# A change to a kernel

A Trainium2 kernel in raw Bass. Each change is traced through the code before it is run; then its result is given, and at the end why.

## The inputs

From the reference program:

~~~python
D_MODEL = 1024
BATCH = 1
SEQ = 256
DEPTH = 2
D_MIX = D_MODEL
HEAD_DIM = 64
A_HEADS = 6
A_DIM = A_HEADS * HEAD_DIM
IDX_HEADS = 4
IDX_DIM = 64
TOPK_MAX = 256
Q_BLOCK = 128
B_HEADS = 6
B_DK = 64
B_DV = 64
B_DIM = B_HEADS * B_DV
HGRN_CHUNK = 64
C_GROUPS = 4
C_DIM = D_MIX - A_DIM - B_DIM
C_GROUP_DIM = C_DIM // C_GROUPS
C_CHUNK = 128
ROPE_THETA = 10000.0
F_DENSE = 2816
N_EXPERTS = 8
TOP_K = 2
F_EXPERT = 3584
N_DENSE = (DEPTH + 1) // 2
N_MOE = DEPTH // 2
EPS = 1e-6
IN_WIDTHS = (A_DIM, HEAD_DIM, HEAD_DIM, IDX_HEADS * IDX_DIM, IDX_DIM, IDX_HEADS, B_HEADS * B_DK, B_HEADS * B_DK, B_HEADS * B_DV, B_HEADS * B_DV, 2 * C_DIM)
IN_DIM = sum(IN_WIDTHS)
NSA_HEADS = 6
NSA_KV_GROUPS = 2
NSA_REP = NSA_HEADS // NSA_KV_GROUPS
N_BRANCH = 3
CMP_LEN = 32
CMP_STRIDE = 16
CMP_HIDDEN = 2 * HEAD_DIM
SEL_BLOCK = 64
SEL_TOP_N = 16
WINDOW = 512
NSA_Q_BLOCK = 32
MLA_HEADS = 5
MLA_Q_RANK = 256
MLA_KV_RANK = 128
MLA_NOPE_DIM = 64
MLA_ROPE_DIM = 32
MLA_V_DIM = 64
def setup_inputs(seed=0):
    out = dict(first_inputs(seed))
    for name, value in second_inputs(seed + 1).items():
        if name != "x":
            out[name + "_2"] = value
    return out
def setup_inputs(seed=0):
    import zlib
    import numpy as np
    out = dict(_drawn_inputs(seed))
    spreads = {}
    factors = {'hgrn_out_norm': 5.238,
     'gmlp_vnorm_g': 7.005,
     'gmlp_vnorm_b': 5.12,
     'gmlp_b_s': 7.888,
     'ln1_gain_2': 2.981,
     'cmp_pos_k_2': 8.0,
     'cmp_pos_v_2': 11.847,
     'mla_q_norm_2': 8.0,
     'mla_kv_norm_2': 8.0,
     'ret_gn_gain_2': 6.437,
     'ln2_gain_2': 4.414}
    for name, (base, spread) in spreads.items():
        noise = np.random.default_rng([zlib.crc32(name.encode()), seed]).standard_normal(out[name].shape)
        drawn = base * np.exp(spread * noise) if base else spread * noise
        out[name] = __import__('jax').numpy.asarray(drawn.astype(out[name].dtype))
    for name, factor in factors.items():
        out[name] = (out[name] * factor).astype(out[name].dtype)
    return out
~~~

## The kernel

This version passes the check below. Parts that the changes do not touch are left out, as marked.

~~~python
from contextlib import ExitStack
import numpy as np
import concourse.bass as bass
from concourse import mybir
F32 = mybir.dt.float32
I32 = mybir.dt.int32
ALU = mybir.AluOpType
ACT = mybir.ActivationFunctionType
AX = mybir.AxisListType.X
P = 128
S = 256
D = 1024
KD = D // P
DEPTH = 2
HD = 64
# ... lines 16 to 21 left out
C = 16
NB = S // C
NCMP = 15
CONST = {}
def constants():
    parts = []
    eye = np.eye(P, dtype=np.float32)
    row = np.arange(P)[:, None]
    col = np.arange(P)[None, :]
    def add(name, a):
        a = np.asarray(a, np.float32)
        a = a.reshape(a.shape[0], -1)
        if a.shape[0] < P:
            a = np.concatenate([a, np.zeros((P - a.shape[0], a.shape[1]), np.float32)])
        CONST[name] = (sum(x.shape[1] for x in parts), a.shape[1])
        parts.append(a)
# ... lines 38 to 54 left out
    def rates(theta, dim, heads, at, width=P):
# ... lines 56 to 71 left out
    for h in range(5):
        g = np.log(1.0 - 2.0 ** (-5.0 - h))
        j = np.arange(P)[:, None]
        i = np.arange(S)[None, :]
        decay[:, h, :S] = np.where(i >= j, np.exp(np.maximum(i - j, 0) * g), 0.0)
# ... lines 77 to 82 stand in the diff
CONSTS = constants()
DECAY = CONST.pop("decay")
VEC, VEC_LOADS = {}, []
def vector_rows():
    at = [0, 0, 0]
    for tile, name, rows in ((0, "c", 8), (0, "g_norm_mix", 16), (0, "g_norm_ffn", 16), (0, "g_final", 8),
                             (0, "ln1_gain_2", 16), (0, "ln2_gain_2", 16), (0, "final_gain_2", 8),
                             (0, "mla_q_norm_2", 4), (0, "mla_kv_norm_2", 2), (0, "hgrn_lb_logits", 6),
                             (1, "b_ada", 96), (2, "cmp_pos_k_2", 32), (2, "cmp_pos_v_2", 32)):
# ... lines 92 to 94 left out
    for name, rows in (("onorm", 2), ("ret_gain", 6)):
# ... lines 96 to 108 left out
def stream_items():
    before = [("ada", 0, i) for i in range(4)]
    experts, after = [], []
# ... lines 112 to 123 stand in the diff
                out += [("gate", g), ("up", g)]
# ... lines 125 to 135 left out
    for layer in range(DEPTH):
# ... lines 137 to 155 left out
    def up(self, engine, *name):
        self.last[engine] = self.last.get(engine, 0) + 1
        if name:
            assert (engine, *name) not in self.names, name
            self.names[(engine, *name)] = self.last[engine]
        return 1
    def at(self, engine, *name):
        if self.known is None:
            return 1
        return self.known[(engine, *name)]
    def now(self, engine):
        return self.last[engine]
def program(nc, given, out, known, stop=None, dumps=None):
    count = Counts(known)
    up, at, now = count.up, count.at, count.now
    with ExitStack() as ctx:
        def sb(name, shape, dt=F32):
            return ctx.enter_context(nc.sbuf_tensor(name, shape, dt))
        def sem(name):
            return ctx.enter_context(nc.semaphore(name))
        ring = sb("ring", [P, SLOTS, SLOT])
        const = sb("const", list(CONSTS.shape))
        vec_rows = sb("vec_rows", [P, 3, P])
# ... lines 179 to 182 left out
        cond = sb("cond", [P, KD])
# ... lines 184 to 188 left out
        SCR = sb("scratch", [P, 13200])
        acc = ctx.enter_context(nc.psum_tensor("acc", [P, 4, 512], F32))
        wrk = ctx.enter_context(nc.psum_tensor("wrk", [P, 4, 512], F32))
        def K(name):
            o, n = CONST[name]
            return const[:, o:o + n]
# ... lines 195 to 209 left out
        params_landed = sem("params_landed")
        landed = [sem(f"landed{i}") for i in range(SLOTS)]
        freed_by_pe = sem("freed_by_pe")
        freed_by_dve = sem("freed_by_dve")
        pe_done, act_done = sem("pe_done"), sem("act_done")
        dve_done, pool_done = sem("dve_done"), sem("pool_done")
# ... lines 216 to 239 left out
                counts["up"] += ffn_groups(width)[item[-1]][1] // P
# ... lines 241 to 342 left out
        pos = SCR[:, 6800:6800 + 2 * S].bitcast(I32).rearrange("p (b t) -> p b t", b=2)
# ... lines 344 to 349 left out
        REST = slice(2 * P, CONSTS.shape[1])
        x_landed, c_landed, rest_landed = sem("x_landed"), sem("c_landed"), sem("rest_landed")
        vec_loads = [(vec_rows[r:r + rows, t, :], flat_rows(g[name])) for name, t, r, rows in VEC_LOADS if name != "c"]
# ... lines 353 to 361 left out
        block = ctx.enter_context(nc.Block())
        stops = {}
        def body_sync(sp):
# ... lines 365 to 374 left out
            if stop is None:
                sources = {"egate": g["moe_w_gate"], "eup": g["moe_w_up"], "edown": g["moe_w_down"]}
                groups = ffn_groups(F_EXPERT)
                with sp.Fori(0, NE) as e:
                    for i, item in enumerate(EXPERTS):
# ... lines 380 to 388 left out
                        src = sources[item[0]][0][e]
# ... lines 390 to 400 left out
        accv = acc[:, :, :].rearrange("p b (h t) -> p (b h) t", t=S)
        T0, T1 = slice(0, P), slice(P, S)
        ident, ones, headsum = K("ident"), K("ones"), K("headsum")
        rstd = mixT[:, 0, :]
        def settle(eng, name, s):
            eng.wait_ge(s, now(name))
        ang = carve(SCR, 7312, 4, S)
        turns = carve(SCR, 8336, 4, S)
        fpos = carve(SCR, 9360, 2, S)
# ... lines 410 to 431 stand in the diff
        def start_pe(pe):
# ... lines 433 to 435 left out
            for k in range(KD):
# ... lines 437 to 442 stand in the diff
            mm.then_inc(pe_done, up("pe", "vec"))
        def start_dve(dve):
            dve.memset(mixT[:, 7, :], 0.0).then_inc(dve_done, up("dve"))
            dve.memset(vec_rows[:, :, :], 0.0).then_inc(dve_done, up("dve", "rows cleared"))
# ... lines 447 to 453 stand in the diff
            dve.tensor_tensor(stat[:, 3:6], a0, stat[:, 0:3], ALU.subtract).then_inc(dve_done, up("dve"))
# ... lines 455 to 464 left out
# ... lines 465 to 470 stand in the diff
            for i, (b, rate) in enumerate(((0, "rate64"), (1, "rate64"), (1, "rate16"), (1, "rate32"))):
                dve.tensor_scalar(ang[:, i, :], fpos[:, b, :], K(rate), None, ALU.mult).then_inc(dve_done, up("dve"))
            settle(dve, "dve", dve_done)
            dve.tensor_scalar(turns, ang, float(1 / (2 * np.pi)), ROUND, ALU.mult, ALU.add).then_inc(dve_done, up("dve"))
# ... lines 475 to 486 left out
# ... lines 487 to 517 stand in the diff
            dve.wait_ge(pe_done, at("pe", "ada sum", last))
            a, b = 4 * first, 4 * last + 4
            dve.tensor_tensor(mods[:, 0, a:b], place, columns("b_ada", a, b - a), ALU.add).then_inc(dve_done, up("dve", "mods", 0, last))
# ... lines 521 to 547 left out
        def gain_dve(dve, l, j):
            sc, name = ((8, "g_norm_mix"), (32, "g_norm_ffn"))[j]
            settle(dve, "dve", dve_done)
            dve.scalar_tensor_tensor(gain[:, 2 * l + j, :], mods[:, l, sc:sc + 8], 1.0, columns(name, 8 * l, 8),
                                     ALU.add, ALU.mult).then_inc(dve_done, up("dve", "gain", l, j))
# ... lines 553 to 561 left out
        def norm_act(act, tag, x_ready, scale_of, shift_of, place=None, wait_scale=(), between=lambda: None):
# ... lines 563 to 593 left out
        def project_pe(pe, tag, plan, i, bank, bank_read):
            name, item, mode, cols, m, p0, places = plan[i]
# ... lines 596 to 599 left out
            for k in range(KD):
# ... lines 601 to 604 left out
                else:
                    t = T0 if mode == "t0" else T1
                    mm = pe.matmul(acc[:, bank, 0:m], hT[:, k, t], cols(k), start=(k == 0), stop=(k == KD - 1))
            if i + 1 == len(plan) or plan[i + 1][1] != item:
# ... lines 609 to 624 stand in the diff
                act.wait_ge(freed_by_pe, freeing(item))
            else:
                act.wait_ge(pe_done, at("pe", "proj", tag, name))
            n = S if mode == "f" else m
            lo, hi = (p0, p0 + m) if mode == "f" else (0, P)
            for j, (place, func, scale) in enumerate(places):
                act.activation(place, acc[lo:hi, bank, 0:n], func, scale=scale)\
                   .then_inc(act_done, up("act", "proj", tag, name) if j == len(places) - 1 else up("act"))
        rope_tmp = [SCR[:, 12176 + 256 * i:12176 + 256 * (i + 1)] for i in range(4)]
        def rope_tile_pe(pe, tag, entry, bank, bank_read, tile_ready):
            name, tile, turn, tab, p0, rows = entry
# ... lines 636 to 640 left out
        def rope_tile_dve(dve, tag, i, entry, bank, tile_ready):
            name, tile, turn, tab, p0, rows = entry
            a, b = rope_tmp[2 * (i % 2)][p0:p0 + rows], rope_tmp[2 * (i % 2) + 1][p0:p0 + rows]
            dve.wait_ge(*tile_ready)
            settle(dve, "dve", dve_done)
            dve.tensor_tensor(a, tile, table[p0:p0 + rows, tab, 0, :], ALU.mult).then_inc(dve_done, up("dve"))
            dve.wait_ge(pe_done, at("pe", "rope", tag, name))
            dve.tensor_tensor(b, acc[p0:p0 + rows, bank, 0:S], table[p0:p0 + rows, tab, 1, :], ALU.mult)\
               .then_inc(dve_done, up("dve"))
            settle(dve, "dve", dve_done)
            dve.tensor_tensor(tile, a, b, ALU.add).then_inc(dve_done, up("dve", "rope", tag, name))
# ... lines 652 to 698 left out
        Z = lambda o, *shape: carve(SCR, o, *shape)
        AT2 = 8448
        flat_h = hT[:, :, :].rearrange("p k t -> p (k t)")
# ... lines 702 to 768 left out
                    dve.tensor_tensor_reduce(out=a_score[tag[0]][u % 2][:, lo:hi], in0=wrk[:, u % 2, lo:hi], in1=b["mask"][:, lo:hi],
                                             scale=b["scale"], scalar=3 * NEG, op0=ALU.add, op1=ALU.max,
                                             accum_out=a_stat(u, 0)[:, t:t + 1]).then_inc(dve_done, up("dve"))
# ... lines 772 to 804 left out
            dve.tensor_copy(b["place"], acc[b["p0"]:b["p0"] + HD, head % 2, 0:S]).then_inc(dve_done, up("dve", "head out", tag, head))
# ... lines 806 to 827 left out
        b_q, b_kk, b_f, b_g = Z(0, 3, S), Z(768, 3, S), Z(1536, 3, S), Z(2304, 3, S)
        b_i, c_u, c_v = Z(3072, 2, 384), Z(3840, 2, S), Z(4352, 2, S)
        s_q, s_k, s_iq, s_ik = Z(4864, 3, S), Z(5632, 1, S), Z(5888, 2, S), Z(6400, 1, S)
# ... lines 831 to 833 left out
        def plan1(l):
            items = [("in1", l, i) for i in range(len(IN1))]
            w = [w_cols(items[i], b - a) for i, (a, b) in enumerate(IN1)]
            def cols(i, c, n):
                return lambda k: w[i][:, k, c:c + n]
# ... lines 839 to 846 stand in the diff
            plan += [(f"bf{j}", items[3], "f", cols(3, P * j, P), P, 0,
                      [(b_f[:, j, :], ACT.Sigmoid, 1.0), (b_kk[:, j, :], ACT.Sigmoid, -1.0)]) for j in range(3)]
            plan += [(f"bq{j}", items[2], "f", cols(2, P * j, P), P, 0, [(b_q[:, j, :], ACT.Copy, 1.0)]) for j in range(3)]
# ... lines 850 to 855 left out
            tiles = [("iq0", s_iq[:, 0, :]), ("iq1", s_iq[:, 1, :]), ("ik", s_ik[:, 0, :]), ("ak", s_k[:, 0, :])]
# ... lines 857 to 874 left out
        def index_dve(dve, l):
            for h in range(4):
                dve.wait_ge(act_done, at("act", "index", l, h))
                for t, (lo, hi) in enumerate(QT):
# ... lines 879 to 883 left out
# ... lines 884 to 889 stand in the diff
# ... lines 890 to 897 left out
            dve.tensor_tensor(s_mask, s_mask, K("causal"), ALU.add).then_inc(dve_done, up("dve", "mask", l))
        def branches1(l):
            out = []
            for h in range(6):
                p0, j = HD * (h % 2), h // 2
                out.append(dict(q=s_q[p0:p0 + HD, j, :], k=s_k[p0:p0 + HD, 0, :], v=lambda t: s_v[:, t, :], mask=s_mask,
# ... lines 904 to 910 stand in the diff
            return (s[:, 0:256], s[:, 256:512], s[:, 512:1024].rearrange("p (g s) -> p g s", g=4), s[0:1, 1024:1536],
                    s[:, 1536:2048].rearrange("p (g t) -> p g t", g=4))
        def gmlp_turn_pe(pe, l):
            g_row, b_row, ws, bs, wsT = gmlp_parts(l)
            pe.wait_ge(*landing(("gmlp", l)))
# ... lines 916 to 919 left out
        def gmlp_mix_pe(pe, l):
            g_row, b_row, ws, bs, wsT = gmlp_parts(l)
            pe.wait_ge(dve_done, at("dve", "wsT", l))
            pe.wait_ge(dve_done, at("dve", "cv", l))
            for j in range(2):
# ... lines 925 to 929 left out
                for p in range(2):
                    i, p0 = 2 * j + p, HD * p
                    mm = pe.matmul(acc[p0:p0 + HD, j, 0:S].rearrange("p (n t) -> p n t", n=2), ones[0:1, 0:HD],
                                   bs[:, i * P:(i + 1) * P].unsqueeze(1).broadcast_to([1, 2, P]), start=False, stop=True,
                                   skip_group_check=True)
# ... lines 935 to 949 left out
        def gmlp_norm_dve(dve, l):
            g_row, b_row, ws, bs, wsT = gmlp_parts(l)
# ... lines 952 to 956 left out
            dve.wait_ge(*landing(("gmlp", l)))
            settle(dve, "dve", dve_done)
# ... lines 959 to 964 stand in the diff
        def gmlp_out_dve(dve, l):
            for j in range(2):
                if j == 0:
                    dve.wait_ge(pe_done, at("pe", "mixed", l, 0))
                else:
                    dve.wait_ge(freed_by_pe, freeing(("gmlp", l)))
                dve.tensor_tensor(mixT[:, 6 + j, :], acc[:, j, 0:S], c_u[:, j, :], ALU.mult).then_inc(dve_done, up("dve", "c out", l, j))
        def grid(v):
            return v.rearrange("p a (b c) -> p (a b) c", c=C)
        NP3 = 3 * NB
        r_w = [b_kk, Z(6800, 3, S)]
# ... lines 976 to 986 stand in the diff
        def band_psum(j, half):
            n = C - j
            return wrk[:, 2 * (j % 2) + half, 0:24 * n]
        wrkv = wrk[:, :, :].rearrange("p b (h t) -> p (b h) t", t=S)
        def turn_values_pe(pe, l):
            pe.wait_ge(act_done, at("act", "proj", ("1", l), "bi1"))
# ... lines 993 to 1014 left out
        def kv_pe(pe, l, a):
            if a == 0:
# ... lines 1017 to 1033 stand in the diff
                if a == 0:
                    pe.wait_ge(act_done, at("act", "kv", l, 2))
# ... lines 1036 to 1042 stand in the diff
            pe.wait_ge(act_done, at("act", "o squares", l))
# ... lines 1044 to 1046 left out
        def turned_values_act(act, l):
            act.wait_ge(pe_done, at("pe", "v turned", l))
            act.activation(r_v, wrkv[:, 0:3, :], ACT.Copy).then_inc(act_done, up("act", "v", l))
# ... lines 1050 to 1084 left out
        def band_dve(dve, l, j):
# ... lines 1086 to 1097 left out
            if j:
                settle(dve, "dve", dve_done)
                dve.tensor_tensor(grid(r_o)[:, :, j:C], grid(r_o)[:, :, j:C], o, ALU.add)\
                   .then_inc(dve_done, up("dve", "band end", l) if j == C - 1 else up("dve"))
# ... lines 1102 to 1125 stand in the diff
                dve.tensor_tensor(r_o[:, a, :], r_o[:, a, :], accv[:, 4 + a, :], ALU.add)\
                   .then_inc(dve_done, up("dve", "o", l) if a == 2 else up("dve"))
        def head_mean_dve(dve, l):
            dve.wait_ge(pe_done, at("pe", "o sums", l))
            rt = r_t.rearrange("p a t -> p (a t)").rearrange("p (h n) -> p h n", h=2)
            dve.tensor_scalar(rt, wrk[:, 0:2, 0:384], 1.0 / HD, EPS, ALU.mult, ALU.add).then_inc(dve_done, up("dve", "o mean square", l))
        def head_norm_dve(dve, l):
            inverse_root_dve(dve, ("o root", l), r_t)
            settle(dve, "dve", dve_done)
            dve.tensor_tensor(r_o, r_o, r_t, ALU.mult).then_inc(dve_done, up("dve"))
# ... lines 1136 to 1226 left out
        def x_ready(l):
# ... lines 1228 to 1241 stand in the diff
                steps += names
            for j in range(C):
                steps += BESIDE_BANDS[l].get(j, ())
# ... lines 1245 to 1250 stand in the diff
                return act_done, at("act", "proj", ("1", l), "ak" if name == "ik" else name)
            if kind == "a":
                return act_done, at("act", "ada parts", int(name))
            if kind == "s":
                return dve_done, at("dve", "mods", 0, int(name))
            return dve_done, at("dve", "rope", ("1", l), name)
# ... lines 1257 to 1260 left out
        def plan1_place(l, name):
            plan = plan1(l)
            return plan, [entry[0] for entry in plan].index(name)
# ... lines 1264 to 1274 stand in the diff
                ada_vec_pe(pe, int(name), bank, bank_read)
            elif kind == "s":
                ada_sum_pe(pe, int(name), acc[:, bank, 0:4], bank_read)
            else:
                i, entry, ready = rope1_entry(l, name)
                rope_tile_pe(pe, ("1", l), entry, bank, bank_read, ready)
        def step1_act(act, l, step):
            n = number1(l, step)
# ... lines 1283 to 1301 stand in the diff
            tag = ("1", l)
# ... lines 1303 to 1311 stand in the diff
            for step in AFTER_INDEX:
                step1_pe(pe, l, step)
            def beside(u):
# ... lines 1315 to 1330 stand in the diff
                kv_pe(pe, l, a)
            items = out_items("out1", l)
# ... lines 1333 to 1342 left out
        def block1_act(act, l):
# ... lines 1344 to 1359 stand in the diff
            att_act(act, tag, branches1(l), beside)
            turned_values_act(act, l)
# ... lines 1362 to 1368 stand in the diff
            for a in range(3):
# ... lines 1370 to 1373 left out
                     None, [(dve_done, at("dve", "gain", l, 1))])
# ... lines 1375 to 1390 stand in the diff
                    gates_dve(dve, l)
            att_dve(dve, tag, branches1(l), beside)
            weigh_dve(dve, l, 0)
            for j in range(C):
                if j + 1 < C:
                    weigh_dve(dve, l, j + 1)
                if j == C - 2:
                    whole_decays_dve(dve, l)
# ... lines 1399 to 1415 stand in the diff
            head_norm_dve(dve, l)
            residual_dve(dve, ("mix", l), mod_col(l, 16), out_waits(tag, out_items("out1", l)))
# ... lines 1418 to 1467 left out
                dve.tensor_tensor(m_cmp[2 + t], m_cmp[2 + t], K("before").rearrange("p (a b) -> p a b", a=NE), ALU.mult)\
# ... lines 1469 to 1781 left out
            def cols(i, c, n):
                return lambda k: w[i][:, k, c:c + n]
# ... lines 1784 to 1897 left out
        STEPS = STEPS_FIRST + tuple(step for steps in BESIDE for step in steps)
# ... lines 1899 to 1986 left out
        UPPER = slice(HD, P)
# ... lines 1988 to 2181 left out
        def end_act(act):
            for t in range(2):
                act.wait_ge(pe_done, at("pe", "result", t))
                act.activation(y_tok[:, t, :], flat_acc[:, t * D:(t + 1) * D], ACT.Copy).then_inc(act_done, up("act", "result", t))
        @block.sync
        def _(sp):
            body_sync(sp)
            for t in range(2):
# ... lines 2190 to 2195 stand in the diff
            block1_act(act, 0)
            dense_act(act)
            block1_act(act, 1)
            route_act(act)
            experts_act(act)
            norm_act(act, ("between",), residual_of(("ffn", 1)), vec_cols("g_final", 0), None, xT)
            for l in range(DEPTH):
                block2_act(act, l)
            norm_act(act, ("end",), residual_of(("mlp", 1)), vec_cols("final_gain_2", 0), None)
            end_act(act)
        @block.tensor
        def _(pe):
            start_pe(pe)
            block1_pe(pe, 0)
            dense_pe(pe)
            block1_pe(pe, 1)
            route_pe(pe)
            experts_pe(pe)
            norm_pe(pe, ("between",))
            for l in range(DEPTH):
                block2_pe(pe, l)
            norm_pe(pe, ("end",))
            end_pe(pe)
        @block.vector
        def _(dve):
            start_dve(dve)
            block1_dve(dve, 0)
            dense_dve(dve)
            block1_dve(dve, 1)
            route_dve(dve)
            experts_dve(dve)
            experts_end_dve(dve)
            norm_dve(dve, ("between",))
            for l in range(DEPTH):
                block2_dve(dve, l)
            norm_dve(dve, ("end",))
# ... lines 2232 to 2249 left out
    _, count = written(None, arrays, _bacc)
    nc, _ = written(count.names, arrays, _bacc)
    r = _run(nc, [{f"in_{name}_dram": a for name, a in arrays.items()}], core_ids=[0])
    return r.results[0]["out_0_dram"]
~~~

## The check

Each version is built for the chip and then run in the instruction-level simulator with its race detector on. The run must end, and the outputs must be finite and agree with the reference within bounds. A version can fail by a data race, a semaphore race, a deadlock, NaN or inf, wrong values, a read of memory that it has not written, or a refusal by the build. The simulator fills memory that was never written with NaN and refuses most reads of bytes that still belong to an earlier tile.

## Change 1, to the kernel above

~~~diff
--- before.py
+++ after.py
@@ -77,6 +77,7 @@
         decay[:, h, S:] = decay[:, h, :P]
     CONST["decay"] = decay.reshape(P, -1).astype(np.float32)
     add("blocks", (np.arange(P)[:, None] // C) == np.arange(P // C)[None, :])
+    add("blocks4", ((np.arange(P)[:, None] // C) % 4) == np.arange(4)[None, :])
     add("slot_ids", np.broadcast_to(np.arange(S)[None, :], (P, S)))
     add("before", np.broadcast_to((np.arange(NE)[None, :] < np.arange(NE)[:, None]).reshape(1, -1), (P, NE * NE)))
     return np.concatenate(parts, 1).astype(np.float32)
@@ -112,12 +113,12 @@
     for layer in range(DEPTH):
         out = before
         for i in IN1_ORDER:
-            if layer == 0 and i == 5:
-                out += [("ada", 0, 4), ("ada", 0, 5), ("ada", 0, 6)]
+            if i == 5:
+                out += [("ada", 0, 4), ("ada", 0, 5)] * (layer == 0) + [("gmlp", layer)]
             out.append(("in1", layer, i))
         if layer == 0:
-            out += [("ada", 0, 7), ("ada", 0, 8), ("ada", 0, 9)]
-        out += [("gmlp", layer)] + [("out1", layer, h) for h in range(2)]
+            out += [("ada", 0, 6), ("ada", 0, 7), ("ada", 0, 8), ("ada", 0, 9)]
+        out += [("out1", layer, h) for h in range(2)]
         if layer == 0:
             groups = ffn_groups(F_DENSE)
             for g in range(len(groups)):
@@ -410,22 +411,25 @@
         TWO_PI_PARTS = (6.28125, 0.0019340515136718750, 2 * np.pi - 6.28125 - 0.0019340515136718750)
         ROUND = 12582912.0
         def start_act(act):
+            for b, name in enumerate(("positions", "positions_2")):
+                r = g[name]
+                act.dma_start(pos[:, b, :], bass.AP(tensor=r.tensor, offset=r.offset, ap=[[0, P], [1, S]])).then_inc(rest_landed, 16)
+            act.dma_start(const[:, REST], g["consts"][:, REST]).then_inc(rest_landed, 16)
             act.wait_ge(pe_done, at("pe", "c turned"))
             act.wait_ge(dve_done, at("dve", "rows cleared"))
             act.activation(cond_first, wrk[:, 0, 0:KD], ACT.Silu).then_inc(act_done, up("act"))
             act.activation(cond[:, :], wrk[:, 0, 0:KD], ACT.Silu).then_inc(act_done, up("act", "cond"))
-            for place, src in vec_loads:
-                act.dma_start(place, src).then_inc(params_landed, 16)
-            for b, name in enumerate(("positions", "positions_2")):
-                r = g[name]
-                act.dma_start(pos[:, b, :], bass.AP(tensor=r.tensor, offset=r.offset, ap=[[0, P], [1, S]])).then_inc(rest_landed, 16)
-            act.dma_start(const[:, REST], g["consts"][:, REST]).then_inc(rest_landed, 16)
             act.wait_ge(pe_done, at("pe", "x turned"))
             act.activation(xT[:, 0:4, :], accv[:, 0:4, :], ACT.Copy).then_inc(act_done, up("act"))
             act.activation(xT[:, 4:8, :], accv[:, 4:8, :], ACT.Copy).then_inc(act_done, up("act", "x"))
-        def tables_act(act):
+        def start_pool(pool):
+            pool.wait_ge(dve_done, at("dve", "rows cleared"))
+            for place, src in vec_loads:
+                pool.dma_start(place, src).then_inc(params_landed, 16)
+        def lower_act(act):
             act.wait_ge(dve_done, at("dve", "lower in"))
             act.activation(stat[:, 3:9], stat[:, 3:9], ACT.Exp).then_inc(act_done, up("act", "lower exp"))
+        def tables_act(act):
             act.wait_ge(dve_done, at("dve", "angles"))
             act.activation(table[:, :, 1, :], ang, ACT.Sin).then_inc(act_done, up("act"))
             act.activation(table[:, :, 0, :], turns, ACT.Sin).then_inc(act_done, up("act", "tables"))
@@ -437,6 +441,7 @@
                 for t in range(2):
                     mm = pe.transpose(accv[:, k, t * P:(t + 1) * P], xin[:, t, k * P:(k + 1) * P], ident)
             mm.then_inc(pe_done, up("pe", "x turned"))
+        def vec_pe(pe):
             pe.wait_ge(params_landed, PARAMS)
             for t in range(3):
                 mm = pe.transpose(wrk[:, 1, t * P:(t + 1) * P], vec_rows[:, t, :], ident)
@@ -447,7 +452,10 @@
         def vec_dve(dve):
             dve.wait_ge(pe_done, at("pe", "vec"))
             dve.tensor_copy(vec[:, :, :].rearrange("p a b -> p (a b)"), wrk[:, 1, 0:3 * P]).then_inc(dve_done, up("dve", "vec"))
-        def tables_dve(dve):
+            dve.wait_ge(act_done, at("act", "cond"))
+            dve.tensor_copy(cond_kept.rearrange("p k c -> p (k c)"), cond_wide.rearrange("p k c -> p (k c)")).then_inc(dve_done, up("dve", "cond kept"))
+            settle(dve, "dve", dve_done)
+        def lower_dve(dve):
             a0, a1 = columns("hgrn_lb_logits", 0, 3), columns("hgrn_lb_logits", 3, 3)
             dve.tensor_tensor(stat[:, 0:3], a0, a1, ALU.max).then_inc(dve_done, up("dve"))
             settle(dve, "dve", dve_done)
@@ -465,6 +473,8 @@
             dve.tensor_tensor(lower[:, 0, :], stat[:, 15:18], stat[:, 15:18], ALU.subtract).then_inc(dve_done, up("dve"))
             settle(dve, "dve", dve_done)
             dve.tensor_tensor(lower[:, 1, :], stat[:, 21:24], stat[:, 15:18], ALU.subtract).then_inc(dve_done, up("dve", "lower"))
+            settle(dve, "dve", dve_done)
+        def tables_dve(dve):
             dve.wait_ge(rest_landed, 48)
             dve.tensor_copy(fpos, pos).then_inc(dve_done, up("dve"))
             settle(dve, "dve", dve_done)
@@ -487,31 +497,35 @@
             dve.tensor_scalar(turns, turns, -1.0, float(np.pi / 2), ALU.mult, ALU.add).then_inc(dve_done, up("dve", "angles"))
         part_sum = [SCR[:, 12176 + 512 * i:12176 + 512 * (i + 1)] for i in range(2)]
         cond_wide = mixT[:, 7, :].rearrange("p (k c) -> p k c", c=32)
+        cond_kept = vec_rows[:, 0:2, :].rearrange("p a (k c) -> p (a k) c", c=32)
         cond_first = cond_wide[:, :, 0:1].rearrange("p k c -> p (k c)")
         def ada_vec_pe(pe, i, bank, bank_read):
             item = ("ada", 0, i)
             w = w_cols(item, 512)
             pe.wait_ge(act_done, at("act", "cond"))
+            weights = cond_wide if i < 4 else cond_kept
+            if i >= 4:
+                pe.wait_ge(dve_done, at("dve", "cond kept"))
             pe.wait_ge(*landing(item))
             if bank_read:
                 pe.wait_ge(*bank_read)
             for later in range(2):
                 for q in range(4):
                     k = 2 * q + later
-                    mm = pe.matmul(acc[32 * q:32 * q + 32, bank, :], cond_wide[:, k, :], w[:, k, :], start=not later, stop=bool(later),
+                    mm = pe.matmul(acc[32 * q:32 * q + 32, bank, :], weights[:, k, :], w[:, k, :], start=not later, stop=bool(later),
                                    skip_group_check=True)
             mm.then_inc(freed_by_pe, 1)
         def ada_vec_act(act, i, bank):
             act.wait_ge(freed_by_pe, freeing(("ada", 0, i)))
-            if i:
-                act.wait_ge(pe_done, at("pe", "ada sum", i - 1))
-            act.activation(part_sum[0], acc[:, bank, :], ACT.Copy).then_inc(act_done, up("act", "ada parts", i))
+            if i >= 2:
+                act.wait_ge(pe_done, at("pe", "ada sum", i - 2))
+            act.activation(part_sum[i % 2], acc[:, bank, :], ACT.Copy).then_inc(act_done, up("act", "ada parts", i))
         def ada_sum_pe(pe, i, place, place_read):
             pe.wait_ge(act_done, at("act", "ada parts", i))
             if place_read:
                 pe.wait_ge(*place_read)
             for j in range(4):
-                mm = pe.matmul(place[:, j:j + 1], part_sum[0][:, j * P:(j + 1) * P], ones[:, 0:1], start=True, stop=True,
+                mm = pe.matmul(place[:, j:j + 1], part_sum[i % 2][:, j * P:(j + 1) * P], ones[:, 0:1], start=True, stop=True,
                                skip_group_check=True)
             mm.then_inc(pe_done, up("pe", "ada sum", i))
         def ada_mods_dve(dve, first, last, place):
@@ -609,16 +623,16 @@
                 mm.then_inc(freed_by_pe, 1)
             else:
                 mm.then_inc(pe_done, up("pe", "proj", tag, name))
-        def project_pair_pe(pe, tag, plan, i, bank, bank_read):
-            entries = plan[i:i + 2]
+        def project_pair_pe(pe, tag, entries, bank, bank_read):
             for name, item, mode, cols, m, p0, places in entries:
                 pe.wait_ge(*landing(item))
-            pe.wait_ge(*bank_read)
+            if bank_read:
+                pe.wait_ge(*bank_read)
             for k in range(KD):
                 mms = [pe.matmul(acc[p0:p0 + m, bank, 0:S], cols(k), hT[:, k, :], start=(k == 0), stop=(k == KD - 1), skip_group_check=True)
                        for name, item, mode, cols, m, p0, places in entries]
-            mms[0].then_inc(freed_by_pe, 1)
-            mms[1].then_inc(pe_done, up("pe", "proj", tag, entries[1][0]))
+            for mm, entry in zip(mms, entries):
+                mm.then_inc(pe_done, up("pe", "proj", tag, entry[0]))
         def project_act(act, tag, plan, i, bank):
             name, item, mode, cols, m, p0, places = plan[i]
             if i + 1 == len(plan) or plan[i + 1][1] != item:
@@ -839,8 +853,8 @@
             def both(tile, scale=1.0):
                 return [(tile[HD * p:HD * p + HD, 0, :], ACT.Copy, scale) for p in range(2)]
             plan = [(f"iq{j}", items[1], "f", cols(1, P * j, P), P, 0, [(s_iq[:, j, :], ACT.Copy, 1.0)]) for j in range(2)]
+            plan += [("ik", items[1], "f", cols(1, 256, HD), HD, 0, both(s_ik))]
             plan += [(f"iw{t}", items[1], f"t{t}", cols(1, 320, 4), 4, 0, [(s_iw[:, t, :], ACT.Copy, 0.5)]) for t in range(2)]
-            plan += [("ik", items[1], "f", cols(1, 256, HD), HD, 0, both(s_ik))]
             plan += [("ak", items[0], "f", cols(0, 384, HD), HD, HD, both(s_k))]
             plan += [(f"aq{j}", items[0], "f", cols(0, P * j, P), P, 0, [(s_q[:, j, :], ACT.Copy, 1.0)]) for j in range(3)]
             plan += [(f"av{t}", items[0], f"t{t}", cols(0, 448, HD), HD, 0, [(s_v[:, t, :], ACT.Copy, 1.0)]) for t in range(2)]
@@ -884,6 +898,7 @@
                     ins.then_inc(dve_done, up("dve", "index", l, h) if t else up("dve"))
                 settle(dve, "dve", dve_done)
             dve.tensor_tensor(s_work, s_work, K("causal"), ALU.add).then_inc(dve_done, up("dve"))
+        def topk_dve(dve, l):
             for _ in range(TOPK // 8):
                 settle(dve, "dve", dve_done)
                 for t, (lo, hi) in enumerate(QT):
@@ -904,7 +919,8 @@
                                 kind="causal", scale=float(HD) ** -0.5, gate=None, first=True, last=True, p0=p0,
                                 place=mixT[p0:p0 + HD, j, :],
                                 ready=[(dve_done, at("dve", "rope", ("1", l), "aq2")), (act_done, at("act", "index", l, 3))] if h == 0 else [],
-                                mask_ready=[(dve_done, at("dve", "mask", l))] if h == 0 else []))
+                                mask_ready=[(dve_done, at("dve", "mask", l))] if h == 0 else [],
+                                v_ready=[bank1_read(l, FIRST_BESIDE, b) for b in range(2)] if h == 0 else []))
             return out
         def gmlp_parts(l):
             s = slot_of(("gmlp", l))
@@ -959,6 +975,8 @@
             dve.tensor_tensor(c_v, c_v, g_row.unsqueeze(1).broadcast_to([P, 2, S]), ALU.mult).then_inc(dve_done, up("dve"))
             settle(dve, "dve", dve_done)
             dve.tensor_tensor(c_v, c_v, b_row.unsqueeze(1).broadcast_to([P, 2, S]), ALU.add).then_inc(dve_done, up("dve", "cv", l))
+        def gmlp_turned_dve(dve, l):
+            g_row, b_row, ws, bs, wsT = gmlp_parts(l)
             dve.wait_ge(pe_done, at("pe", "ws turned", l))
             dve.tensor_tensor(wsT, acc[:, 0, :].rearrange("p (g t) -> p g t", g=4),
                               K("upper").unsqueeze(1).broadcast_to([P, 4, P]), ALU.mult).then_inc(dve_done, up("dve", "wsT", l))
@@ -976,11 +994,13 @@
         r_kdec, r_v = Z(7568, 3, S), Z(8336, 3, S)
         r_qw = [Z(9104, 768), Z(9872, 768)]
         r_t, r_p, r_o = Z(10640, 3, S), Z(11408, 3, S), mixT[:, 3:6, :]
-        r_state = [flat_h[:, 0:1024].rearrange("p (b v) -> p b v", v=HD), flat_h[:, 1024:2048].rearrange("p (b v) -> p b v", v=HD),
-                   Z(3840, NB, HD)]
+        r_state = [flat_h[:, 0:1024].rearrange("p (v b) -> p v b", b=NB), flat_h[:, 1024:2048].rearrange("p (v b) -> p v b", b=NB),
+                   Z(3840, HD, NB)]
         r_kT = Z(4864, 6, P)
-        r_pick = [Z(o, P // C, HD) for o in (5632, 6144, 12176, 12688)]
+        r_pick = [Z(o + 256 * i, 4, HD) for o in (5632, 12176) for i in range(4)]
         r_whole = stat[:, 64:64 + NP3].rearrange("p (a b) -> p a b", b=NB)
+        SCAN = HD // 2
+        r_wide = [Z(512 * a, SCAN, NB) for a in range(3)]
         def band(j):
             n = C - j
             return n, r_qw[j % 2][:, 0:NP3 * n].rearrange("p (a c) -> p a c", c=n)
@@ -1017,17 +1037,27 @@
                 pe.wait_ge(act_done, at("act", "kT", l))
             else:
                 pe.wait_ge(act_done, at("act", "kv", l, a - 1))
-            for n in range(4 * a, 4 * a + 4):
-                h, t = n % 4 // 2, n % 2
-                pe.wait_ge(dve_done, at("dve", "pick", l, n))
-                pe.matmul(acc[HD * h:HD * h + HD, 2 + t, :], r_kT[:, 2 * a + t, HD * h:HD * h + HD],
-                          r_pick[n % 4].rearrange("p b v -> p (b v)"), start=True, stop=True).then_inc(pe_done, up("pe", "kv", l, n))
+            pe.wait_ge(dve_done, at("dve", "pick", l, 4 * a + 3))
+            for t in range(2):
+                for turn in range(2):
+                    for h in range(2):
+                        r = HD * ((h + turn) % 2)
+                        mm = pe.matmul(acc[HD * h:HD * h + HD, 2 + t, 4 * r:4 * r + S], r_kT[r:r + HD, 2 * a + t, HD * h:HD * h + HD],
+                                       r_pick[(4 * a + 2 * h + t) % 8][r:r + HD].rearrange("p b v -> p (b v)"), start=True, stop=True,
+                                       skip_group_check=True)
+            mm.then_inc(pe_done, up("pe", "kv", l, a))
         def kv_act(act, l, a):
             if a == 2:
                 act.wait_ge(dve_done, at("dve", "c out", l, 1))
-            act.wait_ge(pe_done, at("pe", "kv", l, 4 * a + 3))
-            act.activation(r_state[a][:, 1:NB, :].rearrange("p b v -> p (b v)"),
-                           acc[:, 2:4, :].rearrange("p b n -> p (b n)")[:, 0:(NB - 1) * HD], ACT.Copy).then_inc(act_done, up("act", "kv", l, a))
+            act.wait_ge(pe_done, at("pe", "kv", l, a))
+            act.activation(r_state[a][:, :, 1:NB].rearrange("p v b -> p b v"),
+                           acc[:, 2:4, :].rearrange("p b n -> p (b n)")[:, 0:(NB - 1) * HD].rearrange("p (b v) -> p b v", v=HD), ACT.Copy)\
+               .then_inc(act_done, up("act", "kv", l, a))
+        def wide_decays_pool(pool, l):
+            pool.wait_ge(dve_done, at("dve", "whole", l))
+            pool.wait_ge(act_done, at("act", "kdec", l))
+            for a in range(3):
+                pool.tensor_copy(r_wide[a], r_whole[:, a, :].unsqueeze(1).broadcast_to([P, SCAN, NB])).then_inc(pool_done, up("pool", "wide", l, a))
         def inter_pe(pe, l):
             for a in range(3):
                 pe.wait_ge(dve_done, at("dve", "states", l, a))
@@ -1036,7 +1066,7 @@
                 for b in range(NB):
                     for h in range(2):
                         rows = slice(HD * h, HD * h + HD)
-                        mm = pe.matmul(accv[rows, 4 + a, b * C:(b + 1) * C], r_state[a][rows, b, :],
+                        mm = pe.matmul(accv[rows, 4 + a, b * C:(b + 1) * C], r_state[a][rows, :, b],
                                        r_p[rows, a, b * C:(b + 1) * C], start=True, stop=True, skip_group_check=True)
                 mm.then_inc(pe_done, up("pe", "inter", l, a))
         def head_norm_pe(pe, l):
@@ -1102,24 +1132,28 @@
         def whole_decays_dve(dve, l):
             settle(dve, "dve", dve_done)
             ends = r_p.rearrange("p a (b c) -> p a b c", c=C)[:, :, 0:NB - 1, C - 1:C]
+            dve.memset(r_whole[:, :, 0:1], 0.0).then_inc(dve_done, up("dve"))
             dve.tensor_copy(r_whole[:, :, 1:NB].unsqueeze(3), ends).then_inc(dve_done, up("dve"))
             settle(dve, "dve", dve_done)
-            dve.tensor_tensor(r_p, r_p, b_q, ALU.mult).then_inc(dve_done, up("dve"))
+            dve.tensor_tensor(r_p, r_p, b_q, ALU.mult).then_inc(dve_done, up("dve", "whole", l))
         def picks_dve(dve, l, a):
+            if a == 2:
+                dve.wait_ge(pe_done, at("pe", "kv", l, 0))
             for n in range(4 * a, 4 * a + 4):
                 h, t = n % 4 // 2, n % 2
-                if n >= 4:
-                    dve.wait_ge(pe_done, at("pe", "kv", l, n - 4))
-                dve.tensor_tensor(r_pick[n % 4], K("blocks").unsqueeze(2).broadcast_to([P, P // C, HD]),
-                                  b_i[:, t, (2 * a + h) * HD:(2 * a + h + 1) * HD].unsqueeze(1).broadcast_to([P, P // C, HD]),
+                dve.tensor_tensor(r_pick[n % 8], K("blocks4").unsqueeze(2).broadcast_to([P, 4, HD]),
+                                  b_i[:, t, (2 * a + h) * HD:(2 * a + h + 1) * HD].unsqueeze(1).broadcast_to([P, 4, HD]),
                                   ALU.mult).then_inc(dve_done, up("dve", "pick", l, n))
         def states_dve(dve, l, a):
-            dve.memset(r_state[a][:, 0, :], 0.0).then_inc(dve_done, up("dve"))
+            dve.memset(r_state[a][:, :, 0:1], 0.0).then_inc(dve_done, up("dve"))
             dve.wait_ge(act_done, at("act", "kv", l, a))
-            for b in range(1, NB):
-                settle(dve, "dve", dve_done)
-                dve.scalar_tensor_tensor(r_state[a][:, b, :], r_state[a][:, b - 1, :], r_whole[:, a, b:b + 1], r_state[a][:, b, :],
-                                         ALU.mult, ALU.add).then_inc(dve_done, up("dve", "states", l, a) if b == NB - 1 else up("dve"))
+            dve.wait_ge(pool_done, at("pool", "wide", l, a))
+            settle(dve, "dve", dve_done)
+            wide = r_wide[a].rearrange("p v b -> p (v b)")
+            for i in range(HD // SCAN):
+                part = r_state[a][:, SCAN * i:SCAN * (i + 1), :].rearrange("p v b -> p (v b)")
+                dve.tensor_tensor_scan(part, wide, part, 0.0, ALU.mult, ALU.add)\
+                   .then_inc(dve_done, up("dve", "states", l, a) if i == HD // SCAN - 1 else up("dve"))
         def head_sum_dve(dve, l):
             for a in range(3):
                 dve.wait_ge(pe_done, at("pe", "inter", l, max(a, 1)))
@@ -1228,14 +1262,14 @@
             return residual_of(("ffn", 0)) if l else (lambda k: (act_done, at("act", "x")))
         def act_from(wait_names):
             return lambda name: at("act", "proj", wait_names, name)
-        BEFORE_INDEX = ("p iq0", "p iq1", "p iw0", "p iw1", "p ik", "r iq0", "r iq1", "p aq0", "r ik", "p aq1")
-        AFTER_INDEX = ("p aq2", "p av0", "p av1", "p bf0", "r ak", "p bf1", "r aq0", "p bf2", "r aq1", "r aq2")
-        BESIDE_HEADS = (("p bq0",), ("p bq1",), ("p bq2",), ("p bi0",), ("p bi1",), ())
-        BESIDE_BANDS = ({0: ("p cv0",), 1: ("p cv1",), 2: ("p cu0",), 3: ("p cu1",), 4: ("a 4",), 5: ("p bg0", "s 4"), 6: ("a 5",),
-                         7: ("p bg1", "s 5"), 8: ("a 6",), 9: ("p bg2", "s 6"), 10: ("a 7",), 11: ("s 7", "a 8"), 12: ("s 8", "a 9"),
-                         13: ("s 9",)},
-                        {0: ("p cv0",), 1: ("p cv1",), 2: ("p cu0",), 4: ("p cu1",), 6: ("p bg0",), 8: ("p bg1",), 10: ("p bg2",)})
-        WS_TURNED_AT, WS_MIXED_AT = (11, 5), (14, 12)
+        BEFORE_INDEX = ("p iq0", "p iq1", "p ik", "r iq0", "p iw0", "r iq1", "p iw1", "r ik", "p aq0", "r ak")
+        AFTER_INDEX = ("p aq1", "r aq0", "p aq2", "r aq1", "p av0", "p av1", "p bf0", "p bf1", "p bf2", "r aq2")
+        BESIDE_HEADS = (("p bq0",), ("p bq1",), ("p bq2",), ("p bi0",), ("p bi1",), ("p cv0",))
+        BESIDE_BANDS = ({0: ("p cv1",), 1: ("p cu0",), 2: ("p cu1",), 3: ("a 4",), 4: ("s 4",), 5: ("a 5",), 6: ("p bg0", "s 5"), 8: ("p bg1",),
+                         9: ("p bg2",), 10: ("a 6",), 11: ("a 7", "s 6"), 12: ("a 8", "s 7"), 13: ("a 9", "s 8"), 14: ("s 9",)},
+                        {0: ("p cv1",), 1: ("p cu0",), 2: ("p cu1",), 5: ("p bg0",), 8: ("p bg1",), 9: ("p bg2",)})
+        STATS_AT, CENTRED_AT, WS_TURNED_AT, WS_MIXED_AT, PICKS_AT = 2, 4, 4, 7, 14
+        FIRST_BESIDE = len(BEFORE_INDEX) + len(AFTER_INDEX)
         def steps1(l):
             steps = BEFORE_INDEX + AFTER_INDEX
             for names in BESIDE_HEADS:
@@ -1245,6 +1279,11 @@
             return steps
         def number1(l, name):
             return steps1(l).index(name)
+        def bank1(n):
+            return n % 4 if n < FIRST_BESIDE else 2 + n % 2
+        def bank1_read(l, n, bank):
+            users = [i for i in range(n) if bank1(i) == bank]
+            return step1_read(l, users[-1]) if users else None
         def step1_read(l, n):
             kind, _, name = steps1(l)[n].partition(" ")
             if kind == "p":
@@ -1264,11 +1303,11 @@
         def step1_pe(pe, l, step):
             n = number1(l, step)
             kind, _, name = step.partition(" ")
-            bank, bank_read = 2 + n % 2, step1_read(l, n - 2) if n >= 2 else None
+            bank, bank_read = bank1(n), bank1_read(l, n, bank1(n))
             if kind == "p":
                 plan, i = plan1_place(l, name)
                 if name == "ik":
-                    project_pair_pe(pe, ("1", l), plan, i, bank, bank_read)
+                    project_pair_pe(pe, ("1", l), (plan[i], plan[plan1_place(l, "ak")[1]]), bank, bank_read)
                 else:
                     project_pe(pe, ("1", l), plan, i, bank, bank_read)
             elif kind == "a":
@@ -1283,19 +1322,19 @@
             kind, _, name = step.partition(" ")
             if kind == "p":
                 plan, i = plan1_place(l, name)
-                project_act(act, ("1", l), plan, i, 2 + n % 2)
+                project_act(act, ("1", l), plan, i, bank1(n))
                 if name == "ik":
-                    project_act(act, ("1", l), plan, i + 1, 2 + n % 2)
+                    project_act(act, ("1", l), plan, plan1_place(l, "ak")[1], bank1(n))
             elif kind == "a":
-                ada_vec_act(act, int(name), 2 + n % 2)
+                ada_vec_act(act, int(name), bank1(n))
         def step1_dve(dve, l, step):
             n = number1(l, step)
             kind, _, name = step.partition(" ")
             if kind == "r":
                 i, entry, ready = rope1_entry(l, name)
-                rope_tile_dve(dve, ("1", l), i, entry, 2 + n % 2, ready)
+                rope_tile_dve(dve, ("1", l), i, entry, bank1(n), ready)
             elif kind == "s":
-                ada_mods_dve(dve, int(name), int(name), acc[:, 2 + n % 2, 0:4])
+                ada_mods_dve(dve, int(name), int(name), acc[:, bank1(n), 0:4])
         ATTENDED, RECURRENT = (0, 1, 2, 6, 7), (3, 4, 5)
         head_mods = wrk[:, 2, 0:16]
         def block1_pe(pe, l):
@@ -1303,9 +1342,13 @@
             norm_pe(pe, ("mix", l))
             if l == 0:
                 pe.wait_ge(act_done, at("act", "x"))
-                for i in range(4):
-                    ada_vec_pe(pe, i, 2 + i % 2, (act_done, at("act", "ada parts", i - 2)) if i >= 2 else None)
-                    ada_sum_pe(pe, i, head_mods[:, 4 * i:4 * i + 4], None)
+                for i in range(5):
+                    if i < 4:
+                        ada_vec_pe(pe, i, 2 + i % 2, (act_done, at("act", "ada parts", i - 2)) if i >= 2 else None)
+                    if i == 3:
+                        vec_pe(pe)
+                    if i:
+                        ada_sum_pe(pe, i - 1, head_mods[:, 4 * i - 4:4 * i], None)
             for step in BEFORE_INDEX:
                 step1_pe(pe, l, step)
             index_pe(pe, l)
@@ -1315,16 +1358,14 @@
                 for step in BESIDE_HEADS[u]:
                     step1_pe(pe, l, step)
             att_pe(pe, tag, branches1(l), beside)
-            if l == 0:
-                pe.wait_ge(rest_landed, 48)
             turn_values_pe(pe, l)
             for j in range(C):
                 band_pe(pe, l, j)
                 for step in BESIDE_BANDS[l].get(j, ()):
                     step1_pe(pe, l, step)
-                if j == WS_TURNED_AT[l]:
+                if j == WS_TURNED_AT:
                     gmlp_turn_pe(pe, l)
-                if j == WS_MIXED_AT[l]:
+                if j == WS_MIXED_AT:
                     gmlp_mix_pe(pe, l)
             turn_keys_pe(pe, l)
             for a in range(3):
@@ -1344,16 +1385,17 @@
             tag = ("1", l)
             def head_parts():
                 if l == 0:
+                    tables_act(act)
                     for i in range(4):
                         ada_vec_act(act, i, 2 + i % 2)
-                        if i == 1:
-                            tables_act(act)
             norm_act(act, ("mix", l), x_ready(l), gain_col(2 * l), mod_col(l, 0), None, [(dve_done, at("dve", "gain", l, 0))], head_parts)
             for step in BEFORE_INDEX:
                 step1_act(act, l, step)
             index_act(act, l)
             for step in AFTER_INDEX:
                 step1_act(act, l, step)
+            if l == 0:
+                lower_act(act)
             def beside(u):
                 for step in BESIDE_HEADS[u]:
                     step1_act(act, l, step)
@@ -1362,7 +1404,7 @@
             for j in range(C):
                 for step in BESIDE_BANDS[l].get(j, ()):
                     step1_act(act, l, step)
-                if j == WS_TURNED_AT[l]:
+                if j == STATS_AT:
                     root_act(act, at("dve", "cv variance", l), ("cv root", l), stat[:, 20:22])
                 block_keys_act(act, l, j)
             turned_keys_act(act, l)
@@ -1375,16 +1417,20 @@
         def block1_dve(dve, l):
             tag = ("1", l)
             if l == 0:
-                vec_dve(dve)
+                tables_dve(dve)
             norm_dve(dve, ("mix", l))
             if l == 0:
-                tables_dve(dve)
+                vec_dve(dve)
                 ada_mods_dve(dve, 0, 3, head_mods)
                 gain_dve(dve, 0, 0)
             for step in BEFORE_INDEX:
                 step1_dve(dve, l, step)
             index_dve(dve, l)
             for step in AFTER_INDEX:
+                if step == "r aq2":
+                    topk_dve(dve, l)
+                    if l == 0:
+                        lower_dve(dve)
                 step1_dve(dve, l, step)
             def beside(u):
                 if u == 1:
@@ -1399,17 +1445,22 @@
                 band_dve(dve, l, j)
                 for step in BESIDE_BANDS[l].get(j, ()):
                     step1_dve(dve, l, step)
-                if j == WS_TURNED_AT[l]:
+                if j == STATS_AT:
                     gmlp_stats_dve(dve, l)
-                if j == WS_TURNED_AT[l] + 1:
+                if j == CENTRED_AT:
                     gmlp_norm_dve(dve, l)
-                if j == WS_MIXED_AT[l]:
-                    if l == 0:
-                        gain_dve(dve, 0, 1)
+                if j == WS_TURNED_AT + 1:
+                    gmlp_turned_dve(dve, l)
+                if j == WS_MIXED_AT + 1:
                     gmlp_out_dve(dve, l)
-            for a in range(3):
-                picks_dve(dve, l, a)
-            for a in range(3):
+                if j == PICKS_AT:
+                    picks_dve(dve, l, 0)
+                    picks_dve(dve, l, 1)
+            if l == 0:
+                gain_dve(dve, 0, 1)
+            states_dve(dve, l, 0)
+            picks_dve(dve, l, 2)
+            for a in range(1, 3):
                 states_dve(dve, l, a)
             head_sum_dve(dve, l)
             head_mean_dve(dve, l)
@@ -2190,6 +2241,11 @@
                 sp.wait_ge(act_done, at("act", "result", t))
                 sp.dma_start(out[0, t * P:(t + 1) * P, :], y_tok[:, t, :]).then_inc(out_landed, 16)
             sp.wait_ge(out_landed, 32)
+        @block.gpsimd
+        def _(pool):
+            start_pool(pool)
+            for l in range(DEPTH):
+                wide_decays_pool(pool, l)
         @block.scalar
         def _(act):
             start_act(act)
~~~

### Trace

1. Hunks in order.
 - Constant `blocks4` added, 4 columns.
 - Stream order: `("gmlp", layer)` moves before in1 item 5, and ada 6 moves after it.
 - `vec_loads` DMAs move from ACT to Pool; `pos`/`const` DMAs move to the head of ACT. `lower_*` and `tables_*` split; `vec_pe` split off.
 - `cond_kept` in `vec_rows[:, 0:2, :]`; `part_sum` alternates.
 - Pair projection signals `pe_done` for both; `ik` moves before `iw` in the plan.
 - `topk_dve` split; `v_ready` added; gmlp turned part split.
 - State layout becomes v-major, picks get 8 slots, kv matmuls use K=64, Pool writes `r_wide`, and a scan replaces the 15 steps.
 - Step order, `bank1`, PE/ACT/DVE block order, and a gpsimd block.

2. Does the ring still free in stream order? Layer 0 tail of the stream: ada 4, ada 5, gmlp, in1 5, ada 6 to 9, out1. PE releases: `a 4` at band 3, `a 5` at 5, the gmlp mix at 7, `bg2` at 9, `a 6` at 10, then 7, 8, 9. The old schedule (ada 4 to 6 streamed before item 5, released before `bg2`) shows item 5 is the bg item. Layer 1: `cu1` at 2, gmlp 7, bg 9. The orders match.

3. Item 1 loses `mms[0].then_inc(freed_by_pe, 1)`. The new plan is iq0, iq1, ik, iw0, iw1, ak, so `iw1` (step 6) meets `plan[i + 1][1] != item` and frees it. `project_act` for `ik` and `ak` sees a following entry of the same item and waits on `pe_done`, which the pair now gives both. One release, before item 0's at `av1`.

4. Banks: `n % 4` for n < 20. Step 7 `r ik` takes bank 3 and reads back step 3; step 15 `av1` waits rope aq0; step 17 `bf1` waits rope aq1, both before topk on DVE. Step 20 `bq0` takes bank 2, last user step 18; step 21 takes bank 3, last user 19. Banks 0 and 1 are next used by head outputs; `v_ready` names `bf0` (16) and `bf1` (17), neither None. Does `index_pe` use acc 0 or 1? Its lines are left out; the attention's existing wait on act index 3 before scores in `wrk` fits `wrk` use.

5. Head of layer 0. Can ACT and PE lock? ACT: tables (needs angles, DVE's first work), parts 0, 1, then parts 2 after sum 0, parts 3 after sum 1. PE: vec0, vec1, sum0, vec2 (after parts 0), sum1, vec3 (after parts 1), vector transposes, sum2, sum3. DVE: tables, norm, vec, mods. No cycle. The norm's bank and temporaries are left out.

6. `rest_landed` wait removed on PE: PE waits on ACT projections, issued after `tables_act`, which waits for angles, which follow `dve.wait_ge(rest_landed, 48)`. The order is transitive. Pool's DMAs wait for `rows cleared`. Where c is staged is left out; the printed code gives only `wrk[:, 0, 0:KD]` as its turned result.

7. `cond_kept`: 2x4 groups of 32 = 8x32, as `cond_wide`. The copy follows `pe vec` (the last printed reader of `vec_rows`) and `act cond`; `ada_vec_pe` with i >= 4 waits `cond kept`. `mixT[:, 7, :]` is overwritten by `gmlp_out_dve` at band 8, when only ada 6 to 9 remain, all on the kept copy.

8. `part_sum` alternates: parts 8 waits sum 6 (PE band 11), parts 9 waits sum 7 (band 12). Picks 4 to 7 lie at 12176 to 13200, over both buffers. DVE at band 14 does `s 9`, waiting for ada sum 9, before the picks. Every reader is finished.

9. `lower_dve` waits for `lower exp`; ACT reaches `lower_act` after bf2, which needs rope aq1 at most; DVE issues `lower in` after topk. No cycle, and settles separate producer from consumer.

10. gmlp: stats at band 2 need cv0 (beside head 5) and cv1 (band 0). ACT's `root_act` at 2 follows its `cu1` copy. DVE normalises at 4, takes wsT at 5; PE mixes at 7; DVE outputs at 8. In layer 1, is `cu1` ordered before `gmlp_out_dve`? The cv root wait in the normalisation covers the earlier ACT copy.

11. kv matmul: r=0 gives columns 0:256, r=64 gives 256:512, four blocks of 64 each; block index 8t + r/16 + b agrees with `blocks4`. Pick index `(4a+2h+t) % 8` is the writer's `n % 8`. For a=2, slots 0 to 3 are rewritten after `pe kv 0`. Acc banks 2 and 3: PE waits pick 3, issued after `s 9`; for a>0 it waits `act kv a-1`.

12. These matmuls come from different row tiles into one bank and quadrant: h0,r0 then h0,r64, with no wait between. The Trainium skill's PSUM page warns that such TensorE writes can collide on silicon. They are disjoint columns of one in-order queue, and that page's TensorE companion says MATMULs start and complete in order. Whether the simulator flags it stays open: a residual risk.

13. The start flags: each of the four column ranges is one complete group, so clearing bits in the bank loses no sum.

14. Scan: `r_state[a]` is [P, 64, 16]; the ACT copy fills b=1..15 from 960 columns, and DVE's memset fills b=0, disjoint bytes. `r_wide` has `r_whole[0]` = 0, so each v restarts: 0·old + 0 = 0, then whole[b]·S + kv[b-1], the old recurrence. 32·16 = 512 elements per operand, two disjoint passes, both inputs at partition 0. The lhsT slice `[rows, :, b]` has 64 columns at step 16, legal along the partition.

15. `r_wide` covers SCR 0 to 1536, over `b_q` and `b_kk`. Pool waits `whole`, the DVE count after the last read of `b_q` and after weigh(15), and `act kdec` for key copies. DVE waits `wide` before scanning. Layer 1's `r_whole` memset comes after those waits, so Pool's read is ordered. Pool touches SBUF only.

16. `gain_dve(0, 1)` reads mods 32:40 from ada 8 and 9, both done by band 14. `r_state[2]` at 3840 overlays c_u and c_v: DVE has passed both c outs, ACT waits for c out 1.

17. The riskiest new access is Pool's write of `r_wide` over `b_q`/`b_kk`, closed by its waits on `whole` and `kdec`. Remaining doubt sits in unprinted norm scratch, c staging, and the row-tile pattern of step 12. No printed line fails, so the forecast is a pass.

Verdict before the run: it passes the check (chance of passing: 77 in 100).

### Result

The version failed with a data race.

~~~text
PsumBankConflict: PSUM bank conflict (core 0): PE WRITE(acc) and the earlier PE WRITE(acc) both use PSUM bank 2, partitions 0-31, and nothing orders them: the earlier instruction is PE instruction #474 and engine PE is only synchronized with PE instructions through #473. PSUM collision: two Tensor Engine matmuls from different row tiles (stationary operands at SBUF partitions 0 and 64, tiling mode 64x64) write the same PSUM bank quadrant (partitions 0-63 and 0-63) without ordering. The PE array runs different row tiles of one tiling mode concurrently; on trn2 this is NRT error 1004 (PSUM_COLLISION) at 4 or more fp32 columns per matmul and silently wrong sums at 1-2 columns.
Prior Instruction I-3553 :  PE Matmult wait:S[dve_done]>=279 out=[dt.float32@acc_set+1024:[[2048, 64], [1, 256]]] in=[dt.float32@scratch_set+5632:[[13200, 64], [1, 256]], dt.float32@scratch_set+4864:[[13200, 64], [1, 64]]] start_tensor_calc=True stop_tensor_calc=True tile_size=(64, 64) tile_position=(0, 0) 
Current Instruction I-3555 :  PE Matmult out=[dt.float32@acc_set+1280:[[2048, 64], [1, 256]]] in=[dt.float32@scratch_set+850432:[[13200, 64], [1, 256]], dt.float32@scratch_set+849664:[[13200, 64], [1, 64]]] start_tensor_calc=True stop_tensor_calc=True tile_size=(64, 64) tile_position=(64, 0) 
~~~

## Trying a fix

Step 12 names it: I-3553 (row tile 0) and I-3555 (row tile 64) are `h` = 0 at `turn` 0 and 1, both on bank 2, partitions 0-63. The repair tried here puts a completed `pe_done` increment between turns; `inter_pe` keeps each quadrant on one row tile, so needs none.

~~~diff
--- before.py
+++ after.py
@@ -1039,6 +1039,9 @@
                 pe.wait_ge(act_done, at("act", "kv", l, a - 1))
             pe.wait_ge(dve_done, at("dve", "pick", l, 4 * a + 3))
-            for t in range(2):
-                for turn in range(2):
+            for turn in range(2):
+                if turn:
+                    mm.then_inc(pe_done, up("pe"))
+                    settle(pe, "pe", pe_done)
+                for t in range(2):
                     for h in range(2):
                         r = HD * ((h + turn) % 2)
~~~

Within one turn every bank half is written once, and the two row tiles of a bank write different quadrants. The last matmul of turn 0 signals, and the wait covers all four before turn 1. The added counts go through `up`, so named waits follow, and the wait follows its own signal, so it cannot deadlock. The risk left is a fault hidden behind this one, in the scan, Pool's `r_wide` or layer 1. Chance of passing: 80 in 100.

The patched version passed the check.

The run confirms that one completion increment, waited for between the turns, is enough for the check, in both layers and with all outputs; the patched version was not run on a chip. The patch cures the fault: turn 1 starts only once the four matmuls of turn 0 have completed. It gives up overlap between the turns, across the two banks as well, and keeps the K=64 matmuls and the four-block picks.

## Why change 1 failed

The deciding rule is on the Trainium skill's PSUM page and in the message: different row tiles of one tiling mode may not write one bank × quadrant together, whatever the columns. In the passing kernel each kv matmul used all 128 partitions of `r_kT`, so no second row tile existed. On a chip the page measures error 1004 at 4 or more fp32 columns; these matmuls have 256, so a chip run (not run) would be harmed.

The trace in hindsight. Step 12 went wrong. It found the exact pair, "h0,r0 then h0,r64, with no wait between", then set it aside as "disjoint columns of one in-order queue" and "a residual risk". Starting and completing in order does not keep matmuls from overlapping: the Trainium skill's TensorE page gives that order and also shows matmuls of different row tiles running concurrently, starting about 4 ns apart. The check counts a PSUM bank conflict as a data race, so the question that the step left open decided the case. Nothing in the failing `kv_pe` orders turn 1 after turn 0, whatever the other engines do.

Step 17's "No printed line fails" is false for the same reason, and its riskiest new access was not Pool's write but the pair of step 12. Step 13 is right that no sum is lost to cleared bits, but `start` flags do not bear on collisions.

To carry over. When a full-height matmul is split into two row tiles, list bank and quadrants for each tile's output. If two tiles write the same bank × quadrant with no wait between them, disjoint columns and in-order matmuls do not make it safe.
